# A change to a kernel

A Trainium2 kernel in raw Bass. Each change is traced through the code before it is run; then its result is given, and at the end why.

## The inputs

From the reference program:

~~~python
D_MODEL = 2048
BATCH = 1
SEQ = 256
DEPTH = 2
N_A = DEPTH // 2
N_B = DEPTH - N_A
EXPAND = 2
D_INNER = EXPAND * D_MODEL
SSM_HEAD_DIM = 64
N_SSM_HEADS = D_INNER // SSM_HEAD_DIM
D_STATE = 128
N_GROUPS = 8
HEADS_PER_GROUP = N_SSM_HEADS // N_GROUPS
CONV_W = 4
CONV_DIM = D_INNER + 2 * N_GROUPS * D_STATE
IN_DIM = D_INNER + CONV_DIM + N_SSM_HEADS
CHUNK = 128
DIFF_HEAD_DIM = 64
N_DIFF_HEADS = D_MODEL // (2 * DIFF_HEAD_DIM)
Q_BLOCK = 128
NUM_BUCKETS = 32
MAX_DISTANCE = 128
D_FF = 4 * D_MODEL
NORM_EPS = 1e-6
kernel_name = "yoco_mamba2_diffattn_block"
~~~

The reference program's inputs, by name, type and shape:

~~~text
x: float32 [1, 256, 2048]
a_in_proj: float32 [1, 2048, 10304]
a_conv_w: float32 [1, 4, 6144]
a_conv_b: float32 [1, 6144]
a_dt_bias: float32 [1, 64]
a_A_log: float32 [1, 64]
a_D: float32 [1, 64]
a_gate_norm_w: float32 [1, 4096]
a_out_proj: float32 [1, 4096, 2048]
kv_norm_w: float32 [2048]
w_k: float32 [2048, 2048]
w_v: float32 [2048, 2048]
rel_bias: float32 [32, 16]
b_w_q: float32 [1, 2048, 2048]
b_lambda_q1: float32 [1, 64]
b_lambda_k1: float32 [1, 64]
b_lambda_q2: float32 [1, 64]
b_lambda_k2: float32 [1, 64]
b_subln_w: float32 [1, 128]
b_out_proj: float32 [1, 2048, 2048]
norm_pre_mix: float32 [2, 2048]
norm_post_mix: float32 [2, 2048]
norm_pre_mlp: float32 [2, 2048]
norm_post_mlp: float32 [2, 2048]
mlp_w1: float32 [2, 2048, 8192]
mlp_w2: float32 [2, 8192, 2048]
~~~

## The kernel

This version passes the check below. Parts that the changes do not touch are left out, as marked.

~~~python
from contextlib import ExitStack
import numpy as np
import concourse.bass as bass
from concourse import mybir
F32 = mybir.dt.float32
F32R = mybir.dt.float32r
I32 = mybir.dt.int32
BF16 = mybir.dt.bfloat16
ALU = mybir.AluOpType
ACT = mybir.ActivationFunctionType
AX = mybir.AxisListType.X
P = 128
D = 2048
S = 256
MT = S // P
DI = 2 * D
G = 8
R = 8
PD = 64
NS = 128
NH = G * R
TAPS = 4
# ... lines 23 to 25 left out
DT0 = C0 + G * NS
HEADS = 16
HG = 4
QG = HEADS // HG
DH = 64
FF = 4 * D
BLK = 512
KT = D // P
NT = D // BLK
PIECES = 4
BUCKETS = 32
MAX_DISTANCE = 128
LAMBDA_INIT = 0.8 - 0.6 * float(np.exp(-0.3))
# ... lines 39 to 45 stand in the diff
TURN_BANKS = (3, 4, 5, 6, 2, 7, 3, 4)
H_PIECES = ((0, 256), (256, 512), (512, 1024), (1024, 1536), (1536, 2048))
AWAKE = 40
H_STEPS = MT * len(H_PIECES)
# ... lines 50 to 70 left out
        self.raw, self.split = n % RING, n % LEAD
        self.used = number + 1
        self.arrived = 16 * (n // RING + 1)
class Phase:
    def __init__(self, slabs, blocks, before, per_block=1):
        self.slabs, self.blocks, self.per_block, self.next = slabs, blocks, per_block, None
        self.first = self.block0 = self.ready0 = 0
# ... lines 78 to 82 left out
    def slab(self, k, t=0, per=0):
        if per == 0 and k >= self.slabs:
            return self.next.slab(k - self.slabs) if self.next else None
        assert per % LEAD == 0 and per % RING == 0
        n = self.first + k
        slab = Slab(n, n + t * per)
        slab.arrived += t * (16 * per // RING)
        return slab
    def features(self, b):
        return self.ready0 + self.per_block * (b + 1)
def above(value, floor=0):
    return not isinstance(value, int) or value > floor
# ... lines 95 to 98 left out
        self.engine, self.sem, self.base, self.k, self.at = engine, sem, 0, 0, 0
    def mark(self, ins):
        ins.then_inc(self.sem, 1)
        self.k += 1
    def wait(self, back=0):
        self.engine.wait_ge(self.sem, self.at + self.k - back)
# ... lines 105 to 115 left out
def build(nc, w, out):
    mix = Phase(1 + 20 + 7 * 28 + 8, G, None)
    mlp0 = Phase(8 + 7 * 32 + 24, FF // BLK, mix)
    att = Phase(4 * 24 + 4 * 8, QG, mlp0, per_block=HG)
    mlp1 = Phase(8 + 7 * 32 + 24, FF // BLK, att)
    in_proj, out_proj = w["a_in_proj"][0], w["a_out_proj"][0]
# ... lines 122 to 128 stand in the diff
    MLP_FIRST = units(("up", 8), ("next", 8))
    MLP_BODY = units(("acc0", 8), ("up0", 8), ("acc1", 8), ("up1", 8))
# ... lines 131 to 146 left out
    with ctx:
        def sb(name, shape, dt=F32, stack=ctx):
            return stack.enter_context(nc.sbuf_tensor(name, shape, dt))
        rooms = {}
        def halves(name, shape, phase, stack=ctx):
# ... lines 152 to 158 left out
        def sem(name):
            return ctx.enter_context(nc.semaphore(name))
# ... lines 161 to 164 left out
        xhi, xlo = halves("xhl", [P, KT, S], X_PHASE)
        b0 = halves("bhl0", [P, 4, S], B_PHASE[0])
        postw = sb("postw", [P, D])
        junk = sb("junk", [P, 2 * MT, BLK], BF16)
        ident = sb("ident", [P, P])
        ones = sb("ones", [P, P])
        rs_row = sb("rs_row", [P, S])
        par = sb("par", [P, 4 * P])
        subw = sb("subw", [P, 1])
        diag = sb("diag", [P, MT, P])
# ... lines 175 to 177 left out
        sum_y, sum_h, rsy, rsh, ssg, rsg, rsa, rs_x, rs_h, rs_a, rs_k = (
            stat[:, 2 * i:2 * i + 2] for i in range(11))
        neglam = sb("neglam", [P, 4])
        rs_q = sb("rs_q", [P, MT])
        ps = ctx.enter_context(nc.psum_tensor("ps", [P, 8, BLK], F32))
        mem = ExitStack()
        def mb(name, shape, dt=F32):
            return sb(name, shape, dt, mem)
        par_rows = mb("par_rows", [P, 4, P])
        relrow = mb("relrow", [HEADS, BUCKETS])
        bias_row = mb("bias_row", [HEADS, S + P])
        lamv = mb("lamv", [P, 4, DH])
        pre = mb("pre", [P, 6, TAPS - 1 + S])
        conv = mb("conv", [P, 6, S])
        xs = mb("xs", [P, MT, BLK])
# ... lines 193 to 195 left out
        zs = mb("zs", [P, 4, S])
# ... lines 197 to 204 left out
        hd = mb("hd", [P, 3, NH])
        dt = mb("dt", [P, MT, NH])
        da = mb("da", [P, MT, NH])
        cum = mb("cum", [P, MT, NH])
        todend = mb("todend", [P, NH])
        tmp = mb("tmp", [P, 4, MT, NH])
        ecb = tmp[:, :, :, :].rearrange("p q c n -> p q (c n)")
        dcol = mb("dcol", [P, NH // 2])
        cumt = mb("cumt", [NH, S])
        cpar = mb("cpar", [P, TAPS + 1, 6])
        gpar = mb("gpar", [P, 4])
        gcum = mb("gcum", [P, MT, R])
# ... lines 217 to 239 left out
        cum_dram = nc.dram_tensor("cum_scratch", [NH, S], F32, kind="Internal").ap()
# ... lines 241 to 247 stand in the diff
            sem("postw_in"), sem("cum_out"), sem("cumb_in"), sem("bias_out"), sem("tab_in"))
        y_zeroed, acc_added, half_added = sem("y_zeroed"), sem("acc_added"), sem("half_added")
        y_sq, yw_ready, h_new, h_sq, rms_ready = sem("y_sq"), sem("yw_ready"), sem("h_new"), sem("h_sq"), sem("rms_ready")
        rows_cleared = sem("rows_cleared")
        xt_done, x_hi, x_lo = sem("xt_done"), sem("x_hi"), sem("x_lo")
        b_hi, h_ready, u_ready = sem("b_hi"), sem("h_ready"), sem("u_ready")
        xk_hi, xk_lo, rs_spread, rs_row_ready = sem("xk_hi"), sem("xk_lo"), sem("rs_spread"), sem("rs_row_ready")
        dve_chain, act_chain, pool_chain = sem("dve_chain"), sem("act_chain"), sem("pool_chain")
        dt_rows = sem("dt_rows")
# ... lines 257 to 263 stand in the diff
            sem("spread_done"), sem("xs_ready"), sem("pool_ready"), sem("cb_ready"), sem("mt_ready"))
        state_done, state_ready, y_done, zs_ready = (
            sem("state_done"), sem("state_ready"), sem("y_done"), sem("zs_ready"))
        gated, g_sq, g_added, g_summed, sums_read, ecb_ready = (
            sem("gated"), sem("g_sq"), sem("g_added"), sem("g_summed"), sem("sums_read"), sem("ecb_ready"))
# ... lines 269 to 272 left out
        lam_ready, lam_e, subw_ready = sem("lam_ready"), sem("lam_e"), sem("subw_ready")
# ... lines 274 to 276 left out
        def _(sp):
            def load(s, src, tiles):
                free = sp.lower_val(s.n + 1 - RING if isinstance(s.n, int) else sp.snap(s.n + 1 - RING))
                dst = raw[:, s.raw, :].rearrange("p (t n) -> p t n", t=tiles)
                dma = sp.dma_start(dst, src.rearrange("(t p) n -> p t n", p=P))
                if above(s.n, RING - 1):
                    dma.wait_op(lo_ready, free, "sem-ge")
                dma.then_inc(raw_in[s.raw], 16)
# ... lines 285 to 291 stand in the diff
                elif unit == "z":
# ... lines 293 to 304 stand in the diff
            for k, (unit, i) in enumerate(MIX_LAST):
# ... lines 306 to 344 left out
        def _(pool):
# ... lines 346 to 356 left out
            for i, name in enumerate(("a_dt_bias", "a_A_log", "a_D")):
                pool.dma_start(hd[:, i, :], w[name][0].partition_broadcast(P)).then_inc(heads_in, 16)
            for i, name in enumerate(("b_lambda_q1", "b_lambda_k1", "b_lambda_q2", "b_lambda_k2")):
# ... lines 360 to 366 stand in the diff
            for b in range(BUCKETS):
                lo, hi = P + bounds[b], P + bounds[b + 1]
                last = g_.tensor_copy(bias_row[:, lo:hi], relrow[:, b:b + 1].to_broadcast([HEADS, hi - lo]))
            chain.mark(last)
# ... lines 371 to 385 stand in the diff
                chain.wait()
                g_.tensor_tensor(out=zs[:, 0, :], in0=zs[:, 0, :], in1=zs[:, 1, :], op=ALU.add).then_inc(g_added, 1)
# ... lines 388 to 399 stand in the diff
                    pool.wait_ge(cum_out, 16)
                src = cum_dram[bass.ds(g * R, R), :].rearrange("r s -> (r s)").partition_broadcast(P)
                pool.dma_start(cumb[:, :, :].rearrange("p r s -> p (r s)"), src).then_inc(cumb_in, 16)
# ... lines 403 to 408 left out
                for c in range(MT):
# ... lines 410 to 413 left out
                    if c == 0:
                        chain.wait()
                        g_.tensor_tensor(out=xe[:, :].rearrange("p (r d) -> p r d", r=R),
                                         in0=xd[:, 0, :].rearrange("p (r d) -> p r d", r=R),
                                         in1=column_bcast(todend[:, bass.ds(g * R, R)], PD),
# ... lines 419 to 427 stand in the diff
            chain.leave(G - 1, 4)
# ... lines 429 to 446 left out
        def _(act):
            chain = Tally(act, act_chain)
            sc = nc.scalar
            def split(s):
                act.wait_ge(raw_in[s.raw], s.arrived)
                if above(s.n, LEAD - 1):
                    act.wait_ge(slab_used, s.n - LEAD + 1)
                sc.activation(whi[:, s.split, :], raw[:, s.raw, :], ACT.Copy).then_inc(hi_ready, 1)
            def square_sum(slot, src, dst, done):
                sc.activation(junk[:, slot, 0:src.shape[-1]], src, ACT.Square, accum_out=dst).then_inc(done, 1)
            def square_sums(r, ns):
                for n in ns:
                    t, p = n // PIECES, n % PIECES
                    if n >= 2 * MT:
                        act.wait_ge(h_sq, MT * PIECES * r + n + 1 - 2 * MT)
                    square_sum(n % (2 * MT), h[:, t, piece(p)], ssh[:, t, p:p + 1], h_sq)
            def x_half(i, bank, dst, col, done):
                for j in range(2):
                    k = 2 * i + j
                    last = sc.activation(dst[:, k, :], ps[:, bank, j * S:(j + 1) * S], ACT.Copy,
                                         scale=par[:, col + k:col + k + 1])
                last.then_inc(done, 1)
            def x_halves(r, tiles, col):
                for i in tiles:
# ... lines 471 to 478 stand in the diff
                        if (nt, t) == (NT - 1, 0):
                            act.wait_ge(half_added, r + 1)
                        else:
                            act.wait_ge(acc_added, NT * (ph.block0 + ph.blocks - 1) + nt + 1)
                        square_sum(MT * (nt % 2) + t, y[:, t, nt * BLK:(nt + 1) * BLK], ssy[:, t, nt:nt + 1], y_sq)
            def block_hi(dst):
# ... lines 485 to 523 stand in the diff
                last_group = is_last(g, G)
                if ((unit, i) == ("xs", 1) and not first) or ((unit, i) == ("acc", 1) and last_group):
                    act.wait_ge(gated, group)
# ... lines 527 to 544 stand in the diff
                    last.then_inc(silu_done, 1)
# ... lines 546 to 563 left out
                if (unit, i) == STATE[z_first]:
# ... lines 565 to 571 stand in the diff
                    if urgent and k == len(order) - 1:
# ... lines 573 to 576 left out
                    if ahead:
                        split(ahead)
                        act.wait_ge(hi_ready, ahead.used)
# ... lines 580 to 586 stand in the diff
            steps(mix, 217, ACC, lambda u, i: output_norm(mix, 0, i), urgent=True)
# ... lines 588 to 595 left out
                def first_step(unit, i):
                    if unit == "up" and i < 3:
                        x_halves(r, range(2 * i + 2, 2 * i + 4), col)
                    if unit == "up" and i in (3, 4):
                        act.wait_ge(h_new, H_STEPS * r)
                        square_sums(r, range(4 * (i - 3), 4 * (i - 2)))
                    if (unit, i) == RS_USED:
                        spread_rs(r)
                        up(0, 0)
                    if (unit, i) == ("next", 7):
                        up(1, 1)
# ... lines 607 to 666 left out
        def _(dve):
            chain = Tally(dve, dve_chain)
            ve = nc.vector
            def split(s):
                dve.wait_ge(hi_ready, s.n + 1)
                ve.tensor_tensor(out=wlo[:, s.split, :], in0=raw[:, s.raw, :], in1=whi[:, s.split, :].bitcast(F32),
                                 op=ALU.subtract).then_inc(lo_ready, 1)
            def link(ins):
                chain.mark(ins)
                chain.wait()
# ... lines 677 to 698 left out
            def diagonal(rs, done):
                for t in range(MT):
                    ve.tensor_scalar(diag[:, t, :], ident[:, :], rs[:, t:t + 1], None, ALU.mult).then_inc(done, 1)
# ... lines 702 to 729 left out
            def inverse_rms_of_h(r):
                dve.wait_ge(h_sq, MT * PIECES * (r + 1))
                link(ve.reduce_sum(sum_h, ssh, AX))
                inverse_rms(rsh, sum_h, D, 1e-6)
            def x_half(i, bank, hi, lo, col, done):
                for j in range(2):
                    k = 2 * i + j
                    last = ve.scalar_tensor_tensor(
                        out=lo[:, k, :], in0=ps[:, bank, j * S:(j + 1) * S], scalar=par[:, col + k:col + k + 1],
                        in1=hi[:, k, :].bitcast(F32), op0=ALU.mult, op1=ALU.subtract)
                last.then_inc(done, 1)
            def x_halves(r, tiles, col):
                for i in tiles:
                    dve.wait_ge(x_hi, KT // 2 * r + i + 1)
                    x_half(i, TURN_BANKS[i], xhi, xlo, col, x_lo)
# ... lines 745 to 791 left out
            def gate_factor(g):
                dve.wait_ge(g_summed, g)
                ve.tensor_copy(ssg, ps[:, 7, 0:MT]).then_inc(sums_read, 1)
# ... lines 795 to 847 stand in the diff
                ve.tensor_tensor(out=todend[:, :], in0=ps[:, 7, 2 * NH:3 * NH], in1=cum[:, 0, :],
# ... lines 849 to 856 stand in the diff
                    block_lo(*((last_b if unit == "acc" else (bhi[0], blo[0]))))
                if (unit, i) == ("xs", 6) and not first:
# ... lines 859 to 865 stand in the diff
                        for r in range(R):
                            last = ve.tensor_scalar(m[:, c, r, :], cumb[:, r, c * P:(c + 1) * P], gcum[:, c, r:r + 1], 0.0,
                                                    ALU.subtract, ALU.min)
# ... lines 869 to 877 stand in the diff
# ... lines 878 to 881 left out
                    for tap in range(1, TAPS):
                        for f in range(lo, hi):
                            chain.wait(back=hi - lo - 1)
                            ins = ve.scalar_tensor_tensor(
# ... lines 886 to 899 left out
                if (unit, i) == INTRA[z_first]:
                    dve.wait_ge(cb_ready, g + 1)
                    for c in range(MT):
                        dve.wait_ge(decay_done, 2 * g + c + 1)
                        ve.tensor_tensor(out=m[:, c, :, :], in0=m[:, c, :, :],
# ... lines 905 to 910 stand in the diff
# ... lines 911 to 915 left out
                    chain.wait()
# ... lines 917 to 924 stand in the diff
            chain.leave(G - 2, 39)
# ... lines 926 to 929 left out
            def mlp(ph, r, col):
# ... lines 931 to 946 left out
                def first_step(unit, i):
                    if unit == "up" and i < 3:
                        x_halves(r, range(2 * i + 2, 2 * i + 4), col)
                    if (unit, i) == ("up", 5):
                        inverse_rms_of_h(r)
                        diagonal(rsh, rms_ready)
# ... lines 953 to 959 stand in the diff
# ... lines 960 to 1017 left out
            def att_step(first, g, unit, i):
# ... lines 1019 to 1028 left out
                if unit in "qk" and not first:
# ... lines 1030 to 1036 stand in the diff
                    attend(i - 8, g)
# ... lines 1038 to 1051 left out
        def _(pe):
# ... lines 1053 to 1085 left out
            def head_major(s):
                pe.wait_ge(lo_ready, s.n + 1)
                wh, wl = slot(s, KT)
                for k in range(KT):
                    last = three(ps[0:NH, 7, 0:S], (wh[:, k, :], wl[:, k, :]), (xhi[:, k, :], xlo[:, k, :]),
                                 start=k == 0, stop=k == KT - 1)
                last.then_inc(slab_used, 1)
# ... lines 1093 to 1097 left out
            def output(ph, s, i, b, block, banks=OUT_BANKS):
# ... lines 1099 to 1101 left out
                a = 4 * (ph.block0 + b) + nt
# ... lines 1103 to 1119 stand in the diff
                        pe.wait_ge(xk_lo, i - 5)
                for j in range(2):
                    for t in range(MT):
                        k = 2 * i + j
# ... lines 1124 to 1132 stand in the diff
                    last = te.matmul(ps[:, bank, t * P:(t + 1) * P], ones[:, :], diag[:, t, :], start=True, stop=True,
                                     skip_group_check=True)
# ... lines 1135 to 1148 stand in the diff
                    for f in range(4):
# ... lines 1150 to 1157 left out
            def mix_step(first, g, unit, i, s):
                last_group = is_last(g, G)
                z_first = first or last_group
                added = g - 1 if last_group else g
# ... lines 1162 to 1167 stand in the diff
                if unit == "z":
                    if i == 0 and not first:
                        pe.wait_ge(acc_added, 4 * added - (0 if last_group else 1))
                    feature_major(s, i, (3, 4), x)
# ... lines 1172 to 1178 stand in the diff
                            pe.wait_ge(acc_added, 4 * (G - 2) + 1)
# ... lines 1180 to 1185 left out
                if (unit, i) == ("xs", 5) and not first:
# ... lines 1187 to 1196 stand in the diff
                    spread(g)
# ... lines 1198 to 1224 left out
            def sum_squares(g):
                pe.wait_ge(g_added, g)
                for c in range(MT):
                    last = te.matmul(ps[:, 7, c:c + 1], zs[:, 0, c * P:(c + 1) * P], ones[:, 0:1], start=True, stop=True,
# ... lines 1229 to 1240 stand in the diff
            for k, (unit, i) in enumerate(MIX_LAST):
# ... lines 1242 to 1371 left out
~~~

## The check

Each version is built for the chip and then run in the instruction-level simulator with its race detector on. The run must end, and the outputs must be finite and agree with the reference within bounds. A version can fail by a data race, a semaphore race, a deadlock, NaN or inf, wrong values, a read of memory that it has not written, or a refusal by the build. The simulator fills memory that was never written with NaN and refuses most reads of bytes that still belong to an earlier tile. The race detector takes semaphore waits and drains, with what follows from them, as order. Queue order serves between TensorE's matmuls and transposes, except in the row-tile case below; on another engine it does not order a compute instruction's write after an earlier compute instruction's read, whatever the distance. It also counts as data races, when nothing orders them, two engines on one PSUM bank and 32-partition quadrant, reads included; two matmuls from different row tiles of one tiling mode into one bank and quadrant; and two Pool instructions in which different Q7 cores both read or both write the same 16 partitions, the cores being counted from each operand's start partition. A wait on an engine's compute instruction covers its earlier compute instructions. Most reads of SBUF or PSUM bytes last written under another tensor's name are refused, padding included.

## Change 1, to the kernel above

~~~diff
--- before.py
+++ after.py
@@ -39,7 +39,8 @@
 MASKED = -1.0e30
 LEAD = 4
 SLAB = 1024
-SMALL_LOADS = 10
+SMALL_LOADS = 9
+X_PIECE = (0, 1, 2, 2, 3, 3, 4, 4)
 RING = 4
 UNIT = 512
 X_PHASE, KV_PHASE, B_PHASE = 32, 0, (0, 0)
@@ -122,7 +123,7 @@
     w_q, w_k, w_v, o_proj = w["b_w_q"][0], w["w_k"], w["w_v"], w["b_out_proj"][0]
     def units(*names):
         return [(n, i) for n, c in names for i in range(c)]
-    MIX_FIRST = units(("xs", 8), ("bc", 4), ("z", 8))
+    MIX_FIRST = units(("xs", 4)) + units(("dt", 1)) + units(("xs", 8))[4:] + units(("bc", 4), ("z", 8))
     MIX_BODY = units(("xs", 8), ("bc", 4), ("acc", 8), ("z", 8))
     MIX_LAST = units(("xs", 8), ("bc", 4), ("z", 8), ("acc", 8))
     ACC = units(("acc", 8))
@@ -241,7 +242,8 @@
         bias_dram = nc.dram_tensor("bias_scratch", [HEADS, P + S], F32, kind="Internal").ap()
         raw_in = [sem(f"raw_in{i}") for i in range(RING)]
         hi_ready, lo_ready, slab_used = sem("hi_ready"), sem("lo_ready"), sem("slab_used")
-        consts_ready, small_in, x_in = sem("consts_ready"), sem("small_in"), sem("x_in")
+        consts_ready, small_in, norm_in = sem("consts_ready"), sem("small_in"), sem("norm_in")
+        x_in = [sem(f"x_in{n}") for n in range(len(H_PIECES))]
         heads_in, rel_in, lam_in = sem("heads_in"), sem("rel_in"), sem("lam_in")
         par_t, par_ready = sem("par_t"), sem("par_ready")
         postw_in, cum_out, cumb_in, bias_out, tab_in = (
@@ -257,7 +259,7 @@
         dt_done, dt_v, dt_e, dt_l, da_ready, cum_done, cum_ready = (
             sem("dt_done"), sem("dt_v"), sem("dt_e"), sem("dt_l"), sem("da_ready"), sem("cum_done"), sem("cum_ready"))
         cumt_done, cumt_ready, expd_ready = sem("cumt_done"), sem("cumt_ready"), sem("expd_ready")
-        cpar_ready = sem("cpar_ready")
+        cpar_ready, gcum_ready, z_scaled = sem("cpar_ready"), sem("gcum_ready"), sem("z_scaled")
         pre_ready, conv_done, silu_done = sem("pre_ready"), sem("conv_done"), sem("silu_done")
         seg_done, decay_done = sem("seg_done"), sem("decay_done")
         spread_done, xs_ready, pool_ready, cb_ready, mt_ready = (
@@ -285,7 +287,9 @@
             def tile(mat, row, rows, col, cols):
                 return mat[bass.ds(row, rows), bass.ds(col, cols)]
             def mix_load(s, unit, i, g):
-                if unit == "xs":
+                if unit == "dt":
+                    load(s, in_proj[:, DT0:DT0 + NH], 16)
+                elif unit == "xs":
                     load(s, tile(in_proj, 256 * i, 256, XBC0 + g * BLK, BLK), 2)
                 elif unit == "bc":
                     load(s, tile(in_proj, 1024 * (i % 2), 1024, (B0, C0)[i // 2] + g * NS, NS), 8)
@@ -293,12 +297,27 @@
                     load(s, tile(in_proj, 256 * i, 256, g * BLK, BLK), 2)
                 else:
                     load(s, tile(out_proj, (g - 1) * BLK + 256 * (i % 2), 256, BLK * (i // 2), BLK), 2)
-            for t in range(MT):
-                sp.dma_start(h[:, t, :], w["x"][0, t * P:(t + 1) * P, :]).then_inc(x_in, 16)
-            sp.wait_ge(small_in, 16 * SMALL_LOADS)
-            load(mix.slab(0), in_proj[:, DT0:DT0 + NH], 16)
+            def x_load(n):
+                lo, hi = H_PIECES[n]
+                sp.dma_start(h[:, :, lo:hi], w["x"][0, :, lo:hi].rearrange("(t p) n -> p t n", p=P)).then_inc(x_in[n], 16)
+            def rows(dst, lo, vec):
+                n = vec.shape[0] // P
+                sp.dma_start(dst[lo:lo + n, :], vec.rearrange("(r c) -> r c", c=P)).then_inc(small_in, 16)
+            for k, pieces in enumerate(((0,), (1,), (2,), (3, 4))):
+                for n in pieces:
+                    x_load(n)
+                mix_load(mix.slab(k), *MIX_FIRST[k], 0)
+            sp.wait_ge(rows_cleared, 1)
+            for tap in range(TAPS):
+                rows(par_rows[:, 1 + tap // 2, :], 48 * (tap % 2), w["a_conv_w"][0, tap])
+            rows(par_rows[:, 3, :], 0, w["a_conv_b"][0])
+            rows(par_rows[:, 0, :], 32, w["norm_pre_mlp"].rearrange("l d -> (l d)"))
+            rows(par_rows[:, 0, :], 64, w["kv_norm_w"])
+            rows(par_rows[:, 0, :], 80, w["a_gate_norm_w"][0])
+            rows(par_rows[:, 0, :], 112, w["b_subln_w"][0])
             for k, (unit, i) in enumerate(MIX_FIRST):
-                mix_load(mix.slab(1 + k), unit, i, 0)
+                if k >= LEAD:
+                    mix_load(mix.slab(k), unit, i, 0)
             with sp.Fori(0, G - 2) as t:
                 for k, (unit, i) in enumerate(MIX_BODY):
                     mix_load(mix.slab(21 + k, t, 28), unit, i, t + 1)
@@ -360,7 +379,9 @@
                 pool.dma_start(lamv[:, i, :], w[name][0].partition_broadcast(P)).then_inc(lam_in, 16)
             pool.dma_start(relrow[:, :], w["rel_bias"].rearrange("b h -> h b"), allow_slow_non_contiguous=True)\
                 .then_inc(rel_in, 16)
-            pool.dma_start(postw[:, :], w["norm_post_mix"][0].partition_broadcast(P)).then_inc(postw_in, 16)
+            for nt in range(NT):
+                last = g_.memset(y[:, :, nt * BLK:(nt + 1) * BLK], 0.0)
+            last.then_inc(y_zeroed, 1)
             pool.wait_ge(rel_in, 16)
             bounds = bucket_bounds()
             g_.memset(bias_row[:, 0:P], MASKED)
@@ -371,15 +392,13 @@
             chain.wait()
             pool.dma_start(bias_dram, bias_row[:, :]).then_inc(bias_out, 16)
             def zero_y(r):
-                if r > 0:
-                    pool.wait_ge(x_lo, KT // 2 * (r + 1))
+                pool.wait_ge(x_lo, KT // 2 * (r + 1))
                 for nt in range(NT):
                     last = g_.memset(y[:, :, nt * BLK:(nt + 1) * BLK], 0.0)
                 last.then_inc(y_zeroed, 1)
             def next_postw(r, vec):
                 pool.wait_ge(yw_ready, NT * r)
                 pool.dma_start(postw[:, :], vec.partition_broadcast(P)).then_inc(postw_in, 16)
-            zero_y(0)
             def sum_squares(g):
                 pool.wait_ge(g_sq, g)
                 chain.mark(g_.tensor_tensor(out=zs[:, 0:2, :], in0=zs[:, 0:2, :], in1=zs[:, 2:4, :], op=ALU.add))
@@ -388,12 +407,16 @@
             def group(g):
                 if above(g):
                     pool.wait_ge(silu_done, 2 * g)
-                    pool.wait_ge(ecb_ready, g)
                 for lo, n, at0 in ((0, 4, g * 4), (4, 1, 32 + g), (5, 1, 40 + g)):
                     for tp in range(TAPS + 1):
                         col = P * (1 + tp // 2) + 48 * (tp % 2)
-                        g_.tensor_copy(cpar[:, tp, lo:lo + n], par[:, bass.ds(col + at0, n)])
-                g_.tensor_copy(gcum[:, :, :], cum[:, :, bass.ds(g * R, R)]).then_inc(cpar_ready, 1)
+                        last = g_.tensor_copy(cpar[:, tp, lo:lo + n], par[:, bass.ds(col + at0, n)])
+                last.then_inc(cpar_ready, 1)
+                if above(g):
+                    pool.wait_ge(ecb_ready, g)
+                else:
+                    pool.wait_ge(expd_ready, 1)
+                g_.tensor_copy(gcum[:, :, :], cum[:, :, bass.ds(g * R, R)]).then_inc(gcum_ready, 1)
                 if not above(g):
                     pool.wait_ge(cumt_ready, 1)
                     pool.dma_start(cum_dram, cumt[:, :]).then_inc(cum_out, 16)
@@ -419,9 +442,9 @@
                                          op=ALU.mult)
                 g_.tensor_tensor(out=yg[:, :, :], in0=conv[:, 0:4, :], in1=column_bcast(dcol[:, bass.ds(g * 4, 4)], S),
                                  op=ALU.mult).then_inc(pool_ready, 1)
-            pool.wait_ge(expd_ready, 1)
-            pool.wait_ge(par_ready, 1)
+            pool.wait_ge(par_ready, 2)
             group(0)
+            pool.dma_start(postw[:, :], w["norm_post_mix"][0].partition_broadcast(P)).then_inc(postw_in, 16)
             with pool.Fori(0, G - 1) as t:
                 chain.enter(t, 4)
                 group(t + 1)
@@ -471,8 +494,8 @@
                     act.wait_ge(xt_done, KT // 2 * r + i + 1)
                     x_half(i, TURN_BANKS[i], xhi, col, x_hi)
             def spread_rs(r):
-                act.wait_ge(rs_spread, r)
-                sc.activation(rs_row[:, :], ps[:, {1: 6, 2: 2, 3: 6}[r], 0:S], ACT.Copy).then_inc(rs_row_ready, 1)
+                act.wait_ge(rs_spread, r + 1)
+                sc.activation(rs_row[:, :], ps[:, 2 if r == 2 else 6, 0:S], ACT.Copy).then_inc(rs_row_ready, 1)
             def output_norm(ph, r, i):
                 for nt in {2: (0,), 4: (1,), 6: (2,), 7: (3,)}.get(i, ()):
                     for t in range(MT):
@@ -485,39 +508,40 @@
                 for f in range(4):
                     last = sc.activation(dst[:, f, :], yg[:, f, :], ACT.Copy, scale=gpar[:, f:f + 1])
                 last.then_inc(b_hi, 1)
-            def rows(dst, lo, vec):
-                n = vec.shape[0] // P
-                act.dma_start(dst[lo:lo + n, :], vec.rearrange("(r c) -> r c", c=P)).then_inc(small_in, 16)
             act.wait_ge(rows_cleared, 1)
-            rows(par_rows[:, 0, :], 0, w["norm_pre_mix"].rearrange("l d -> (l d)"))
-            rows(par_rows[:, 0, :], 32, w["norm_pre_mlp"].rearrange("l d -> (l d)"))
-            rows(par_rows[:, 0, :], 64, w["kv_norm_w"])
-            rows(par_rows[:, 0, :], 80, w["a_gate_norm_w"][0])
-            rows(par_rows[:, 0, :], 112, w["b_subln_w"][0])
-            for tap in range(TAPS):
-                rows(par_rows[:, 1 + tap // 2, :], 48 * (tap % 2), w["a_conv_w"][0, tap])
-            rows(par_rows[:, 3, :], 0, w["a_conv_b"][0])
-            act.wait_ge(x_in, 16 * MT)
-            square_sums(0, range(MT * PIECES))
+            act.dma_start(par_rows[0:32, 0, :], w["norm_pre_mix"].rearrange("l (r c) -> (l r) c", c=P)).then_inc(norm_in, 16)
             act.wait_ge(par_t, 1)
-            sc.activation(par[:, :], ps[:, 0, :], ACT.Copy).then_inc(par_ready, 1)
+            sc.activation(par[:, 0:32], ps[:, 2, 0:32], ACT.Copy).then_inc(par_ready, 1)
             act.wait_ge(par_ready, 1)
-            sc.mul(subw[:, :], par[:, 112:113], 1.0 - LAMBDA_INIT).then_inc(subw_ready, 1)
-            for k in range(2):
+            for k in range(LEAD):
+                x_halves(0, (k,), 0)
                 split(mix.slab(k))
-            for i in range(KT // 2):
-                act.wait_ge(xt_done, i + 1)
-                x_half(i, i, xhi, 0, x_hi)
-            for k in range(2, LEAD):
-                split(mix.slab(k))
-            split(mix.slab(LEAD))
-            act.wait_ge(dt_v, 1)
-            sc.activation(tmp[:, 1, :, :], tmp[:, 0, :, :], ACT.Exp, scale=-1.0)
-            sc.activation(hd[:, 1, :], hd[:, 1, :], ACT.Exp).then_inc(dt_e, 1)
-            act.wait_ge(dt_l, 1)
-            sc.activation(tmp[:, 3, :, :], tmp[:, 2, :, :], ACT.Ln).then_inc(dt_e, 1)
-            act.wait_ge(lam_ready, 1)
-            sc.activation(neglam[:, 2:4], neglam[:, 0:2], ACT.Exp).then_inc(lam_e, 1)
+            x_halves(0, (4, 5), 0)
+            def first_step(unit, i):
+                if unit == "xs" and i in (0, 1):
+                    x_halves(0, (6 + i,), 0)
+                if unit == "xs" and i in (2, 3):
+                    for n in range(len(H_PIECES)):
+                        act.wait_ge(x_in[n], 16)
+                    square_sums(0, range(4 * (i - 2), 4 * (i - 1)))
+                if (unit, i) == ("xs", 4):
+                    act.wait_ge(dt_v, 1)
+                    sc.activation(tmp[:, 1, :, :], tmp[:, 0, :, :], ACT.Exp, scale=-1.0)
+                    sc.activation(hd[:, 1, :], hd[:, 1, :], ACT.Exp).then_inc(dt_e, 1)
+                    act.wait_ge(lam_ready, 1)
+                    sc.activation(neglam[:, 2:4], neglam[:, 0:2], ACT.Exp).then_inc(lam_e, 1)
+                    act.wait_ge(dt_l, 1)
+                    sc.activation(tmp[:, 3, :, :], tmp[:, 2, :, :], ACT.Ln).then_inc(dt_e, 1)
+                if (unit, i) == ("xs", 5):
+                    act.wait_ge(par_t, 2)
+                    sc.activation(par[:, 32:], ps[:, 2, 32:], ACT.Copy).then_inc(par_ready, 1)
+                    act.wait_ge(par_ready, 2)
+                    sc.mul(subw[:, :], par[:, 112:113], 1.0 - LAMBDA_INIT).then_inc(subw_ready, 1)
+                if (unit, i) == ("xs", 7):
+                    spread_rs(0)
+                if (unit, i) == ("bc", 1):
+                    act.wait_ge(cum_ready, 1)
+                    sc.activation(todend[:, :], todend[:, :], ACT.Exp).then_inc(expd_ready, 1)
             def mix_step(first, g, unit, i):
                 z_first = first or is_last(g, G)
                 group = g + 1 if unit == "acc" else g
@@ -527,18 +551,9 @@
                     sc.activation(zs[:, :, :], yg[:, :, :], ACT.Square).then_inc(g_sq, 1)
                 if ((unit, i) == ("xs", 2) and not first) or ((unit, i) == ("acc", 2) and last_group):
                     block_hi(last_b[0] if unit == "acc" else bhi[0])
-                if (unit, i) == ("xs", 7):
-                    if not first:
-                        act.wait_ge(silu_done, 2 * g)
-                    for b in range(2):
-                        sc.activation(pre[:, 2 * b:2 * b + 2, TAPS - 1:], ps[:, b, :].rearrange("p (f s) -> p f s", f=2),
-                                      ACT.Copy).then_inc(pre_ready, 1)
-                    if first:
-                        act.wait_ge(cum_ready, 1)
-                        sc.activation(todend[:, :], todend[:, :], ACT.Exp).then_inc(expd_ready, 1)
+                if first:
+                    first_step(unit, i)
                 if (unit, i) == ("bc", 3):
-                    sc.activation(pre[:, 4:6, TAPS - 1:], ps[:, 2, :].rearrange("p (f s) -> p f s", f=2),
-                                  ACT.Copy).then_inc(pre_ready, 1)
                     act.wait_ge(conv_done, 2 * g + 1)
                     for f in range(4):
                         last = sc.activation(conv[:, f, :], conv[:, f, :], ACT.Silu, bias=cpar[:, TAPS, f:f + 1])
@@ -565,7 +580,8 @@
                     act.wait_ge(state_done, g + 1)
                     sc.activation(state[:, :], ps[:, 7, :], ACT.Copy).then_inc(state_ready, 1)
                 if (unit, i) == ("z", 7):
-                    sc.activation(zs[:, :, :].rearrange("p (b f) s -> p b (f s)", b=2), ps[:, 3:5, :], ACT.Silu).then_inc(zs_ready, 1)
+                    act.wait_ge(z_scaled, g + 1)
+                    sc.activation(zs[:, :, :], zs[:, :, :], ACT.Silu).then_inc(zs_ready, 1)
             def steps(ph, first_k, order, body, t=0, per=0, urgent=False):
                 for k, (unit, i) in enumerate(order):
                     ahead = ph.slab(first_k + k + LEAD, t, per)
@@ -580,7 +596,7 @@
                     else:
                         act.wait_ge(slab_used, ph.slab(first_k + k).used)
                     body(unit, i)
-            steps(mix, 1, MIX_FIRST, lambda u, i: mix_step(True, 0, u, i))
+            steps(mix, 0, MIX_FIRST, lambda u, i: mix_step(True, 0, u, i))
             with act.Fori(0, G - 2) as t:
                 steps(mix, 21, MIX_BODY, lambda u, i: mix_step(False, t + 1, u, i), t, 28)
             steps(mix, 189, MIX_LAST, lambda u, i: mix_step(False, G - 1, u, i))
@@ -795,53 +811,69 @@
                 dve.wait_ge(sums_read, g)
                 inverse_rms(rsg, ssg, BLK, 1e-5)
             ve.memset(par_rows[:, :, :], 0.0).then_inc(rows_cleared, 1)
-            inverse_rms_of_h(0)
-            dve.wait_ge(consts_ready, 1)
-            diagonal(rsh, rms_ready)
-            for k in range(2):
+            dve.wait_ge(par_ready, 1)
+            for k in range(LEAD):
+                x_halves(0, (k,), 0)
                 split(mix.slab(k))
-            dve.wait_ge(par_ready, 1)
-            for i in range(KT // 2):
-                dve.wait_ge(x_hi, i + 1)
-                x_half(i, i, xhi, xlo, 0, x_lo)
-            for k in range(2, LEAD):
-                split(mix.slab(k))
-            split(mix.slab(LEAD))
-            dve.wait_ge(heads_in, 48)
-            dve.wait_ge(slab_used, mix.slab(0).used)
-            ve.tensor_copy(cumt[:, :], ps[0:NH, 7, 0:S]).then_inc(dt_rows, 1)
-            dve.wait_ge(dt_done, 1)
-            link(ve.tensor_tensor(out=dt[:, :, :], in0=ps[:, 7, 0:2 * NH].rearrange("p (c n) -> p c n", c=MT),
-                                  in1=hd[:, 0, :].unsqueeze(1).to_broadcast([P, MT, NH]), op=ALU.add))
-            link(ve.tensor_scalar(tmp[:, 0, :, :], dt[:, :, :], -1.0, None, ALU.mult))
-            ve.tensor_tensor(out=tmp[:, 0, :, :], in0=tmp[:, 0, :, :], in1=dt[:, :, :], op=ALU.max).then_inc(dt_v, 1)
-            link(ve.tensor_scalar(dt[:, :, :], dt[:, :, :], 0.0, None, ALU.max))
-            dve.wait_ge(dt_e, 1)
-            ve.tensor_scalar(tmp[:, 2, :, :], tmp[:, 1, :, :], 1.0, None, ALU.add).then_inc(dt_l, 1)
-            dve.wait_ge(dt_l, 1)
-            link(ve.tensor_scalar(tmp[:, 0, :, :], tmp[:, 2, :, :], 1.0, None, ALU.is_equal))
-            dve.wait_ge(dt_e, 2)
-            link(ve.scalar_tensor_tensor(out=tmp[:, 2, :, :], in0=tmp[:, 2, :, :], scalar=-1.0,
-                                         in1=tmp[:, 0, :, :], op0=ALU.add, op1=ALU.add))
-            link(ve.tensor_tensor(out=tmp[:, 3, :, :], in0=tmp[:, 3, :, :], in1=tmp[:, 0, :, :], op=ALU.add))
-            link(ve.reciprocal(tmp[:, 2, :, :], tmp[:, 2, :, :]))
-            link(ve.tensor_tensor(out=tmp[:, 3, :, :], in0=tmp[:, 3, :, :], in1=tmp[:, 1, :, :], op=ALU.mult))
-            link(ve.tensor_tensor(out=tmp[:, 3, :, :], in0=tmp[:, 3, :, :], in1=tmp[:, 2, :, :], op=ALU.mult))
-            link(ve.tensor_tensor(out=dt[:, :, :], in0=dt[:, :, :], in1=tmp[:, 3, :, :], op=ALU.add))
-            ve.scalar_tensor_tensor(out=da[:, :, :], in0=dt[:, :, :], scalar=-1.0,
-                                    in1=hd[:, 1, :].unsqueeze(1).to_broadcast([P, MT, NH]),
-                                    op0=ALU.mult, op1=ALU.mult).then_inc(da_ready, 1)
-            for half in range(2):
-                rows = slice(half * PD, (half + 1) * PD)
-                ve.tensor_copy(dcol[rows, :], hd[rows, 2, half::2])
-            dve.wait_ge(lam_in, 64)
-            for i in range(2):
-                link(ve.tensor_tensor(out=lamv[:, 2 * i, :], in0=lamv[:, 2 * i, :], in1=lamv[:, 2 * i + 1, :], op=ALU.mult))
-                last = ve.reduce_sum(neglam[:, i:i + 1], lamv[:, 2 * i, :], AX)
-            last.then_inc(lam_ready, 1)
-            dve.wait_ge(lam_e, 1)
-            link(ve.tensor_tensor(out=neglam[:, 1:2], in0=neglam[:, 3:4], in1=neglam[:, 2:3], op=ALU.subtract))
-            link(ve.tensor_scalar(neglam[:, 0:1], neglam[:, 1:2], -LAMBDA_INIT, None, ALU.add))
+            x_halves(0, (4, 5), 0)
+            def lambdas():
+                dve.wait_ge(lam_in, 64)
+                for i in range(2):
+                    link(ve.tensor_tensor(out=lamv[:, 2 * i, :], in0=lamv[:, 2 * i, :], in1=lamv[:, 2 * i + 1, :], op=ALU.mult))
+                    last = ve.reduce_sum(neglam[:, i:i + 1], lamv[:, 2 * i, :], AX)
+                last.then_inc(lam_ready, 1)
+            def time_steps():
+                dve.wait_ge(heads_in, 48)
+                dve.wait_ge(dt_done, 1)
+                for c in range(MT):
+                    chain.mark(ve.scalar_tensor_tensor(out=dt[:, c, :], in0=ps[:, 7, c * NH:(c + 1) * NH], scalar=rsh[:, c:c + 1],
+                                                       in1=hd[:, 0, :], op0=ALU.mult, op1=ALU.add))
+                chain.wait()
+                link(ve.tensor_scalar(tmp[:, 0, :, :], dt[:, :, :], -1.0, None, ALU.mult))
+                ve.tensor_tensor(out=tmp[:, 0, :, :], in0=tmp[:, 0, :, :], in1=dt[:, :, :], op=ALU.max).then_inc(dt_v, 1)
+                link(ve.tensor_scalar(dt[:, :, :], dt[:, :, :], 0.0, None, ALU.max))
+                dve.wait_ge(dt_e, 1)
+                ve.tensor_scalar(tmp[:, 2, :, :], tmp[:, 1, :, :], 1.0, None, ALU.add).then_inc(dt_l, 1)
+                dve.wait_ge(dt_l, 1)
+                link(ve.tensor_scalar(tmp[:, 0, :, :], tmp[:, 2, :, :], 1.0, None, ALU.is_equal))
+                dve.wait_ge(dt_e, 2)
+                link(ve.scalar_tensor_tensor(out=tmp[:, 2, :, :], in0=tmp[:, 2, :, :], scalar=-1.0,
+                                             in1=tmp[:, 0, :, :], op0=ALU.add, op1=ALU.add))
+                link(ve.tensor_tensor(out=tmp[:, 3, :, :], in0=tmp[:, 3, :, :], in1=tmp[:, 0, :, :], op=ALU.add))
+                link(ve.reciprocal(tmp[:, 2, :, :], tmp[:, 2, :, :]))
+                link(ve.tensor_tensor(out=tmp[:, 3, :, :], in0=tmp[:, 3, :, :], in1=tmp[:, 1, :, :], op=ALU.mult))
+                link(ve.tensor_tensor(out=tmp[:, 3, :, :], in0=tmp[:, 3, :, :], in1=tmp[:, 2, :, :], op=ALU.mult))
+                link(ve.tensor_tensor(out=dt[:, :, :], in0=dt[:, :, :], in1=tmp[:, 3, :, :], op=ALU.add))
+                ve.scalar_tensor_tensor(out=da[:, :, :], in0=dt[:, :, :], scalar=-1.0,
+                                        in1=hd[:, 1, :].unsqueeze(1).to_broadcast([P, MT, NH]),
+                                        op0=ALU.mult, op1=ALU.mult).then_inc(da_ready, 1)
+                for half in range(2):
+                    rows = slice(half * PD, (half + 1) * PD)
+                    ve.tensor_copy(dcol[rows, :], hd[rows, 2, half::2])
+                dve.wait_ge(lam_e, 1)
+                link(ve.tensor_tensor(out=neglam[:, 1:2], in0=neglam[:, 3:4], in1=neglam[:, 2:3], op=ALU.subtract))
+                link(ve.tensor_scalar(neglam[:, 0:1], neglam[:, 1:2], -LAMBDA_INIT, None, ALU.add))
+            def first_step(unit, i):
+                if unit == "xs" and i in (0, 1):
+                    x_halves(0, (6 + i,), 0)
+                if unit == "dt":
+                    ve.tensor_copy(cumt[:, :], ps[0:NH, 7, 0:S]).then_inc(dt_rows, 1)
+                    inverse_rms_of_h(0)
+                    dve.wait_ge(consts_ready, 1)
+                    diagonal(rsh, rms_ready)
+                    lambdas()
+                if (unit, i) == ("xs", 4):
+                    time_steps()
+                if (unit, i) == ("xs", 7):
+                    dve.wait_ge(rs_row_ready, 1)
+                if (unit, i) == ("bc", 0):
+                    mix_cum()
+                if (unit, i) == ("bc", 2):
+                    dve.wait_ge(cumt_done, 1)
+                    ve.tensor_copy(cumt[:, :], ps[0:NH, 7, 0:S]).then_inc(cumt_ready, 1)
+            def times_rs(dst, src, done):
+                ve.tensor_tensor(out=dst, in0=src.rearrange("p (f s) -> p f s", s=S),
+                                 in1=rs_row[:, :].unsqueeze(1).to_broadcast([P, dst.shape[1], S]), op=ALU.mult).then_inc(done, 1)
             def mix_cum():
                 dve.wait_ge(cum_done, 1)
                 link(ve.tensor_copy(cum[:, :, :], ps[:, 7, 0:2 * NH].rearrange("p (c n) -> p c n", c=MT)))
@@ -849,8 +881,8 @@
                                  op=ALU.subtract).then_inc(cum_ready, 1)
             def mix_step(first, g, unit, i):
                 z_first = first or is_last(g, G)
-                if first and (unit, i) == ("xs", 4):
-                    mix_cum()
+                if first:
+                    first_step(unit, i)
                 group = g + 1 if unit == "acc" else g
                 if ((unit, i) == ("xs", 3) and not first) or ((unit, i) == ("acc", 3) and is_last(g, G)):
                     dve.wait_ge(b_hi, group)
@@ -859,7 +891,7 @@
                     gate_factor(g)
                 if (unit, i) == (("z", 1) if z_first else ("xs", 4)):
                     dve.wait_ge(cumb_in, 16 * (g + 1))
-                    dve.wait_ge(cpar_ready, g + 1)
+                    dve.wait_ge(gcum_ready, g + 1)
                     if not first:
                         dve.wait_ge(y_done, g)
                     for c in range(MT):
@@ -869,9 +901,10 @@
                     last.then_inc(seg_done, 1)
                 if (unit, i) in (("xs", 7), ("bc", 3)):
                     lo, hi = (0, 4) if unit == "xs" else (4, 6)
-                    if first and unit == "xs":
-                        dve.wait_ge(cumt_done, 1)
-                        ve.tensor_copy(cumt[:, :], ps[0:NH, 7, 0:S]).then_inc(cumt_ready, 1)
+                    if not first:
+                        dve.wait_ge(conv_done, 2 * g + (unit == "bc"))
+                    for b in range(lo // 2, hi // 2):
+                        times_rs(pre[:, 2 * b:2 * b + 2, TAPS - 1:], ps[:, b, :], pre_ready)
                     dve.wait_ge(cpar_ready, g + 1)
                     dve.wait_ge(pre_ready, 3 * g + (2 if unit == "xs" else 3))
                     if not first:
@@ -905,6 +938,7 @@
                                          in1=cbm[:, c, :].unsqueeze(1).to_broadcast([P, R, P]), op=ALU.mult)\
                             .then_inc(mt_ready, 1)
                 if (unit, i) == ("z", 7):
+                    times_rs(zs[:, :, :], ps[:, 3:5, :].rearrange("p b n -> p (b n)"), z_scaled)
                     dve.wait_ge(y_done, g + 1)
                     dve.wait_ge(pool_ready, g + 1)
                     dve.wait_ge(ecb_ready, g + 1)
@@ -917,8 +951,8 @@
                     link(ve.tensor_tensor(out=yg[:, :, P:], in0=yg[:, :, P:], in1=carried, op=ALU.add))
                     dve.wait_ge(zs_ready, g + 1)
                     ve.tensor_tensor(out=yg[:, :, :], in0=yg[:, :, :], in1=zs[:, :, :], op=ALU.mult).then_inc(gated, 1)
+            steps(mix, 0, MIX_FIRST, lambda u, i: mix_step(True, 0, u, i))
             dve.wait_ge(y_zeroed, 1)
-            steps(mix, 1, MIX_FIRST, lambda u, i: mix_step(True, 0, u, i))
             with dve.Fori(0, G - 2) as t:
                 chain.enter(t, 39)
                 steps(mix, 21, MIX_BODY, lambda u, i: mix_step(False, t + 1, u, i), t, 28)
@@ -953,7 +987,7 @@
                     if (unit, i) == RS_USED:
                         if r == 1:
                             dve.wait_ge(bias_out, 16)
-                        dve.wait_ge(rs_row_ready, r)
+                        dve.wait_ge(rs_row_ready, r + 1)
                         up(0, 0)
                     if (unit, i) == ("next", 7):
                         up(1, 1)
@@ -1030,7 +1064,7 @@
                     attend(i + 8 * (unit == "k"), g - 1)
                 if (unit, i) == ("k", 7):
                     if first:
-                        dve.wait_ge(rs_row_ready, 2)
+                        dve.wait_ge(rs_row_ready, 3)
                     ve.tensor_tensor(out=kt_[:, :, :], in0=ps[:, 3:5, :].rearrange("p b (f s) -> p (b f) s", f=2),
                                      in1=rs_row[:, :].unsqueeze(1).to_broadcast([P, HG, S]), op=ALU.mult).then_inc(k_copied, 1)
                 if unit == "v":
@@ -1103,17 +1137,11 @@
                 if i % 2 == 0 and ph is not mix and (nt >= 2 or ph in (mlp0, mlp1) or is_last(b, ph.blocks) or (ph is att and b == 2)):
                     pe.wait_ge(acc_added, a - 1)
                 token_major(s, i % 2, 2, banks[nt], block)
-            def transpose_scaled_x():
-                pe.wait_ge(rms_ready, MT)
-                for i in range(KT // 2):
-                    for j in range(2):
-                        for t in range(MT):
-                            k = 2 * i + j
-                            last = te.matmul(ps[:, i, j * S + t * P:j * S + (t + 1) * P], h[:, t, k * P:(k + 1) * P],
-                                             diag[:, t, :], start=True, stop=True, skip_group_check=True)
-                    last.then_inc(xt_done, 1)
             def transpose_x(r, i):
-                pe.wait_ge(h_new, H_STEPS * (r - 1) + MT * (1, 2, 3, 3, 4, 4, 5, 5)[i])
+                if r > 0:
+                    pe.wait_ge(h_new, H_STEPS * (r - 1) + MT * (X_PIECE[i] + 1))
+                else:
+                    pe.wait_ge(x_in[X_PIECE[i]], 16)
                 if i >= 6:
                     pe.wait_ge(x_lo, KT // 2 * r + i - 5)
                     if r == 2:
@@ -1124,9 +1152,9 @@
                         last = te.transpose(ps[:, TURN_BANKS[i], j * S + t * P:j * S + (t + 1) * P], h[:, t, k * P:(k + 1) * P],
                                             ident[:, :])
                 last.then_inc(xt_done, 1)
-            def keep_awake():
-                for n in range(AWAKE):
-                    te.transpose(ps[:, TURN_BANKS[4], (n % 4) * P:(n % 4 + 1) * P], ident[:, :], ident[:, :])
+            def keep_awake(times=AWAKE, bank=TURN_BANKS[4]):
+                for n in range(times):
+                    te.transpose(ps[:, bank, (n % 4) * P:(n % 4 + 1) * P], ident[:, :], ident[:, :])
             def spread_rs(r, bank):
                 pe.wait_ge(rms_ready, MT * (r + 1))
                 for t in range(MT):
@@ -1135,14 +1163,14 @@
                 last.then_inc(rs_spread, 1)
             x, xk = (xhi, xlo), (khi, klo)
             pe.wait_ge(consts_ready, 1)
-            pe.wait_ge(small_in, 16 * SMALL_LOADS)
-            for i in range(4):
-                last = te.transpose(ps[:, 0, i * P:(i + 1) * P], par_rows[:, i, :], ident[:, :])
-            last.then_inc(par_t, 1)
-            pe.wait_ge(par_ready, 1)
-            transpose_scaled_x()
-            pe.wait_ge(x_lo, 8)
-            head_major(mix.slab(0))
+            keep_awake(8, 0)
+            pe.wait_ge(norm_in, 16)
+            te.transpose(ps[:, 2, 0:32], par_rows[0:32, 0, :], ident[0:32, 0:32]).then_inc(par_t, 1)
+            def turn_rows():
+                pe.wait_ge(small_in, 16 * SMALL_LOADS)
+                for i in range(4):
+                    last = te.transpose(ps[:, 2, i * P:(i + 1) * P], par_rows[:, i, :], ident[:, :])
+                last.then_inc(par_t, 1)
             def spread(g):
                 pe.wait_ge(silu_done, 2 * g + 2)
                 for c in range(MT):
@@ -1162,6 +1190,8 @@
                 if unit == "xs":
                     feature_major(s, i, (0, 1), x)
                 if unit == "bc":
+                    if i == 0 and first:
+                        pe.wait_ge(par_ready, 2)
                     if i == 0 and not first:
                         pe.wait_ge(gated, g)
                     feature_major(s, i % 2, (2,), x, tiles=8, cols=P, half=i // 2, last_i=1)
@@ -1172,7 +1202,7 @@
                 if unit == "acc":
                     if last_group:
                         if i == 2:
-                            pe.wait_ge(zs_ready, G)
+                            pe.wait_ge(z_scaled, G)
                         if i == 4:
                             pe.wait_ge(gated, G)
                         if i == 6:
@@ -1187,10 +1217,18 @@
                     sum_squares(g)
                 if (unit, i) == ("acc", 5) and last_group:
                     sum_squares(G)
-                if first and (unit, i) == ("xs", 0):
+                if first and (unit, i) == ("xs", 4):
                     turn_dt()
-                if first and (unit, i) == ("xs", 3):
+                    turn_rows()
+                if first and (unit, i) == ("xs", 6):
+                    spread_rs(0, 6)
+                if first and (unit, i) == ("xs", 7):
                     decays()
+                if first and (unit, i) == ("bc", 1):
+                    pe.wait_ge(cum_ready, 1)
+                    for c in range(MT):
+                        last = te.transpose(ps[0:NH, 7, c * P:(c + 1) * P], cum[:, c, :], ident[:, :])
+                    last.then_inc(cumt_done, 1)
                 if (unit, i) == SPREAD[z_first]:
                     if not z_first:
                         pe.wait_ge(acc_added, 4 * (g - 1) + 3)
@@ -1229,12 +1267,20 @@
                                      skip_group_check=True)
                 last.then_inc(g_summed, 1)
             for k, (unit, i) in enumerate(MIX_FIRST):
-                mix_step(True, 0, unit, i, mix.slab(1 + k))
-                if (unit, i) == ("xs", 6):
-                    pe.wait_ge(cum_ready, 1)
-                    for c in range(MT):
-                        last = te.transpose(ps[0:NH, 7, c * P:(c + 1) * P], cum[:, c, :], ident[:, :])
-                    last.then_inc(cumt_done, 1)
+                if k < 4:
+                    if k == 2:
+                        pe.wait_ge(par_ready, 1)
+                    transpose_x(0, 2 * k)
+                    transpose_x(0, 2 * k + 1)
+                if k == 0:
+                    keep_awake(12, 0)
+                if unit == "xs":
+                    pe.wait_ge(x_lo, i + 1)
+                if unit == "dt":
+                    pe.wait_ge(x_lo, KT // 2)
+                    head_major(mix.slab(k))
+                else:
+                    mix_step(True, 0, unit, i, mix.slab(k))
             with pe.Fori(0, G - 2) as t:
                 for k, (unit, i) in enumerate(MIX_BODY):
                     mix_step(False, t + 1, unit, i, mix.slab(21 + k, t, 28))
~~~

### Trace

1. The hunks in order.
 - Constants: `SMALL_LOADS` 10 to 9; new `X_PIECE`.
 - `MIX_FIRST` gains `dt` as its fifth unit (21 units).
 - Semaphores: `norm_in`, five `x_in`, `gcum_ready`, `z_scaled`.
 - SP: x arrives in five column pieces between slabs 0..3, then nine `rows` DMAs, then slabs 4 on.
 - Pool: y memset early, postw DMA late, `cpar_ready` split from `gcum_ready`.
 - Act: `par` copied in two parts from bank 2, x halves interleaved, the `pre` and z copies removed, `rs_row` from bank 6 for r=0.
 - DVE: `first_step`, `time_steps`, `lambdas`; `times_rs` from banks 0..2 and 3..4; `cumt` and `cum` moved.
 - `rs_row_ready` thresholds rise by one.
 - PE: unscaled `transpose_x(0, i)`, `turn_rows`, `spread_rs(0, 6)`, later `cumt` transpose; last acc waits `z_scaled`.

2. Counts. SP's `small_in`: four taps, conv bias, pre_mlp, kv, gate, subln make 9, matching `16 * SMALL_LOADS`. pre_mix goes through `norm_in`: 2x2048/128 = 32 rows. Each x piece has its own semaphore, so 16 means that one DMA has landed. Both row writers wait `rows_cleared`. Slabs: `MIX_FIRST` covers 0..20, the body begins at 21, and the phase total `1 + 20 + ...` is unchanged. The dt slab holds 16 tiles of 64 = 1024 columns, equal to `SLAB`.

3. Can startup deadlock? PE k=0 issues transposes 0,1, then xs 0 needs `x_lo` 1 and slab 0's `lo_ready` 1. Act does x half 0, split 0, half 1, split 1; DVE mirrors this. Half 2 needs `xt_done` 3, from PE k=1, which beside its x piece needs only xs 0. Halves 4,5 need PE k=2, which needs xs 1 and `par_ready` 1, already set. Act's first step splits slab 4: its load needs `lo_ready` 1 and its slot needs `slab_used` 1. Halves 6,7 need PE k=3, past xs 2 (`x_lo` 3, `lo_ready` 3). The dt unit needs `x_lo` 8 and `lo_ready` 5, both reached in DVE steps 0 and 1. No cycle.

4. Bank reuse of the x tiles: banks 3,4,5,6,2,7,3,4. Tile 6 into bank 3 waits `x_lo` 1 and tile 7 waits `x_lo` 2, the DVE reads of tiles 0 and 1; Act's reads precede through `x_hi`. Tile 4 shares bank 2 with the first parameter transpose, and `if k == 2: pe.wait_ge(par_ready, 1)` puts it after Act's copy. Warm-up transposes use bank 0 on PE alone; xs 0 starts there afterwards.

5. `turn_rows` rewrites bank 2 after xs 4, by when dt has waited `x_lo` 8, so tile 4 is read. Act reads `ps[:, 2, 32:]` after `par_t` 2. `bc` writes bank 2 only after `pe.wait_ge(par_ready, 2)`. The 32-row transpose has matching operands: [32,128], identity [32,32], output [128,32]. Columns 0..31 of `par` hold pre_mix and are not overwritten. Early x halves read columns 0..15 only; Pool's `cpar` copies wait `par_ready` 2.

6. The dt chain. Bank 7 held tile 5, read by `x_lo` 8, then `head_major` writes it. DVE copies it in the dt step; its wait stands in the omitted DVE `steps`. The printed `k` 7 code reads PSUM there with no wait of its own, which is consistent with one. `turn_dt`'s body is omitted too. `time_steps` waits `dt_done` and `heads_in`; Act's Exp of `hd` follows `dt_v`, hence `heads_in`. DVE order: `dt_v`, wait `dt_e` 1, `dt_l`, wait `dt_e` 2. Act order: wait `dt_v`, first `dt_e`, `lam_ready` (set in the earlier dt step), wait `dt_l`, second `dt_e`. No cycle. `lam_e` is raised between those, before DVE's wait on it.

7. `rsh` needs `h_sq` 8: Act makes 4 sums at xs 2 and 4 at xs 3, after all x pieces. DVE waits in dt, later than both. `rms_ready` reaches 2, matching `MT * (0 + 1)`. The spread goes to bank 6 after tile 3 has been read; Act copies it at xs 7 and DVE waits `rs_row_ready` 1. Act's r map 2 -> bank 2, else 6, agrees with the old 1:6, 2:2, 3:6. Printed consumers move to r+1 and 3. Omitted PE lines cannot be checked for further thresholds.

8. The decay chain. `da_ready` comes at xs 4 and PE `decays` at xs 7. DVE reads at bc 0 and gives `cum_ready`; PE bc 1 transposes into bank 7 only after it; DVE copies at bc 2. Is DVE held before bc 0? Its xs 7 needs `cpar_ready` 1, from Pool after `par_ready` 2, from Act xs 5, from PE xs 4. `cpar_ready` now precedes Pool's `expd_ready` wait, so the circle through `cum_ready` is absent. `cumt` is rewritten after `cumt_done`, later than `turn_dt` on PE. `gcum` follows `expd_ready`, thus `cum_ready`; `dcol`, earlier on DVE, is covered too.

9. `times_rs` into `pre`. Are the old tap reads finished? For group g, xs waits `conv_done` 2g and bc waits 2g+1; two increments come per group, so group g-1's taps are done. The `pre_ready` counts stay three per group. PE's next writes to banks 0..2 follow `spread`'s `silu_done` 2g+2, which follows both convolutions and these reads, except the acc writes to banks 0 and 1 in the middle groups, which wait `pre_ready` 3g+2. Operands: one PSUM tensor and one SBUF tensor, legal under the Trainium skill's PSUM page, which allows at most one PSUM tensor input to a VectorE instruction.

10. z: DVE writes `zs` at z 7. Earlier readers were Pool and PE's `sum_squares`; DVE has passed `gate_factor`'s `g_summed` g. Act's in-place Silu waits `z_scaled` g+1, and gating waits `zs_ready`. The shape is 2x512 = 4x256. In the last group acc 2 waits `z_scaled` G, which marks the only z-bank read; later banks wait `gated` G, after Act's Silu. Other groups are held by `gated` at bc 0.

11. Pool's `cpar` overwrite for g>0 waits `silu_done` 2g, covering the tap and bias uses; `gcum` keeps `ecb_ready` g. The Pool chain stays at 4 marks per body and DVE at 39, since `times_rs` marks nothing. y is zeroed long before the first body acc, and `y_zeroed` is waited there. postw still gives one increment before its later replacement.

12. Values. x is now scaled only by the norm weight; xs, bc and z are multiplied by rs per token along the free axis, and dt by `rsh` per token on partitions. Every in-projection output receives the factor once, before the conv or bias.

13. Weighing: no certain fault was found. The riskiest new accesses are DVE's PSUM reads in `times_rs`, closed by `pre_ready`, `silu_done`, `gated` and `z_scaled`; the remaining doubt is in omitted thresholds and the DVE `steps` body. The forecast is a pass.

Verdict before the run: it passes the check (chance of passing: 80 in 100).

### Result

The version passed the check. It also gave the right result on a Trainium2 chip.

## Why change 1 passed

A near version failed with a data race:

~~~text
PsumBankConflict: PSUM bank conflict (core 0): PE WRITE(ps) and the earlier Activation READ(ps) both use PSUM bank 2, partitions 0-31, and nothing orders them: the earlier instruction is Activation instruction #42 and engine PE is only synchronized with Activation instructions through #40.
Prior Instruction I-1455 : ACT Activation wait:S[par_t]>=2 out=[dt.float32@par_set+32:[[512, 128], [1, 480]]] in=[dt.float32@ps_set+1056:[[4096, 128], [1, 480]], 0, 1, 0] func=ActivationFunctionType.Copy  update:S[par_ready]++1
[cut]
~~~

From that version to this one:

~~~diff
--- before.py
+++ after.py
@@ -1191,4 +1191,6 @@
                     feature_major(s, i, (0, 1), x)
                 if unit == "bc":
+                    if i == 0 and first:
+                        pe.wait_ge(par_ready, 2)
                     if i == 0 and not first:
                         pe.wait_ge(gated, g)
@@ -1223,6 +1225,4 @@
                 if first and (unit, i) == ("xs", 7):
                     decays()
-                if first and (unit, i) == ("bc", 0):
-                    pe.wait_ge(par_ready, 2)
                 if first and (unit, i) == ("bc", 1):
                     pe.wait_ge(cum_ready, 1)
~~~

The easiest place to break is bank 2, which the first group now uses in turn for the `norm_pre_mix` transpose, x tile 4, `turn_rows` and the `bc` product. `turn_rows` writes the whole bank after `xs` 4. Activation reads it with `par[:, 32:], ps[:, 2, 32:]`. The first `bc` unit then writes `ps` bank 2 by `feature_major(s, i % 2, (2,), ...)`. The line `if i == 0 and first: pe.wait_ge(par_ready, 2)` stands before that call, so the copy has completed.

The near version had the same wait under `("bc", 0)` further down `mix_step`, after `feature_major` had issued its matmuls. The message names an Activation read, I-1455, waiting `par_t` at 2 and raising `par_ready`: that copy. The PE write is not named by id; it is likely the first `bc` product. PE was synchronized with Activation only through #40, while the read is #42.

The rule, from the message, the PSUM page of the Trainium skill and the check above: two engines must not touch one bank and quadrant at once, and only waits and drains, with what follows from them, placed before the second access order them.

The trace in hindsight. The trace reached the real protection: step 5 decided it, by tying the bank 2 rewrite to `pe.wait_ge(par_ready, 2)` ahead of the `bc` write. Recounted: nine `rows` loads, 21 units in `MIX_FIRST`, 1024 columns in the dt slab, `x_lo` at 8 before the dt unit, three `pre_ready` increments per group. Step 13 named the `times_rs` reads as riskiest, where the near version broke at the copy of step 5. Steps 6, 7 and 13 left the DVE wait, `turn_dt` and the unseen `rs_spread` or `rs_row_ready` thresholds open; steps 9 and 11 also lean on left-out positions and mark counts. The passing run settles these for the checker, and the chip run gave the right result.

To carry over. When a PSUM bank is given a further short use between two owners, check that the wait for its reader stands before the call that issues the next owner's first matmul, and not merely in the same unit.
